# A change to a kernel

A Trainium2 kernel in Tile. Each change is traced through the code before it is run; then its result is given, and at the end why.

## The inputs

From the reference program:

~~~python
D_MODEL = 2048
BATCH = 1
SEQ = 256
DEPTH = 2
DEC_BATCH = 8
DEC_SEQ = 8
PAST_LEN = 2048
PAGE_SIZE = 128
A_HEADS = 8
A_HEAD_DIM = D_MODEL // 16
A_WIDTH = A_HEADS * A_HEAD_DIM
MOBA_BLOCK = 256
MOBA_TOPK = 3
MOBA_Q_CHUNK = 32
REL_BUCKETS = 32
REL_MAX_DIST = 128
B_HEADS = 4
B_HEAD_DIM = D_MODEL // 8
B_WIDTH = B_HEADS * B_HEAD_DIM
MLSTM_CHUNK = 64
C_WIDTH = D_MODEL
CONV_K = 3
N_EVEN = (DEPTH + 1) // 2
N_ODD = DEPTH // 2
EVEN_SPLITS = (A_WIDTH,) * 4 + (B_WIDTH,) * 5 + (B_HEADS, B_HEADS)
EVEN_IN = sum(EVEN_SPLITS)
EVEN_MIX = A_WIDTH + B_WIDTH
ODD_IN = 4 * C_WIDTH
ALPHA = (2.0 * DEPTH) ** 0.25
BETA = (8.0 * DEPTH) ** -0.25
LN_EPS = 1e-5
kernel_name = 'moba_mlstm_shortconv_deepnorm_step'
~~~

The reference program's inputs, by name, type and shape:

~~~text
x_prompt: float32 [1, 256, 2048]
x_sample: float32 [8, 8, 2048]
cache_k: float32 [1, 160, 128, 8, 128]
cache_v: float32 [1, 160, 128, 8, 128]
page_table: int32 [8, 16]
state_C: float32 [1, 8, 4, 256, 256]
state_n: float32 [1, 8, 4, 256]
state_m: float32 [1, 8, 4]
state_conv: float32 [1, 8, 2, 2048]
w_in_even: float32 [1, 2048, 9224]
w_out_even: float32 [1, 2048, 2048]
mlstm_gate_bias: float32 [1, 8]
mlstm_norm_g: float32 [1, 1024]
rel_bias: float32 [8, 32]
w_in_odd: float32 [1, 2048, 8192]
w_out_odd: float32 [1, 2048, 2048]
conv_w: float32 [1, 3, 2048]
ln_g: float32 [2, 2048]
ln_b: float32 [2, 2048]
~~~

## The kernel

This version passes the check below. Parts that the changes do not touch are left out, as marked.

~~~python
import math
from contextlib import ExitStack
import concourse.bass as bass
import concourse.tile as tile
from concourse import mybir
from concourse._compat import with_exitstack
F32 = mybir.dt.float32
F32R = mybir.dt.float32r
I32 = mybir.dt.int32
AF = mybir.ActivationFunctionType
OP = mybir.AluOpType
AX = mybir.AxisListType
# ... lines 13 to 15 left out
T = 256
NB = 8
NS = 8
N = T + NB * NS
KT = D // 128
AH = 8
BH = 4
DK = 256
NPG = 16
NPOOL = 160
NEG = -1e30
ALPHA = (2.0 * 2) ** 0.25
EPS = 1e-5
SCALE = 128 ** -0.5
EVEN_TILES = 73
N_TILES = EVEN_TILES + 16 + 64 + 16
C_ID, C_CM, C_SM, C_LT, C_OB, C_END = 0, 128, 256, 320, 384, 392
S_LG, S_LB, S_NG, S_CW, S_GB, S_M0, S_REL, S_HIST, S_END = 0, 32, 64, 72, 120, 122, 130, 138, 394
HOLD = "hold"
# ... lines 35 to 38 left out
BETWEEN = 4
SLACK = 0.1
LATE = 3.5
def _rev(ap, first, n):
    return bass.AP(tensor=ap.tensor, offset=ap.offset + first, ap=[list(ap.ap[0]), [-1, n]])
def _free(ap, off, dims):
    return bass.AP(tensor=ap.tensor, offset=ap.offset + off, ap=[list(ap.ap[0])] + [list(d) for d in dims])
class Plan:
    def __init__(self):
        self.pe = self.act = self.dve = self.dma = self.t = 0.0
    def spend(self, engine, cost):
        self.t = max(getattr(self, engine), self.t) + cost
        setattr(self, engine, self.t)
        self.t += 0.1
# ... lines 53 to 58 left out
class Metered:
    def __init__(self, plan, engine, obj, fixed, rate):
        self.__dict__.update(plan=plan, engine=engine, obj=obj, cost=(fixed, rate))
    def __getattr__(self, name):
        return self.plan.metered(self.engine, getattr(self.obj, name), *self.cost)
class Chain:
    def __init__(self, plan):
        self.plan = plan
        self.queue = []
        self.urgent = []
        self.done = set()
        self.names = set()
        self.held = False
        self.t = 0.0
    def add(self, name, gen):
        self.names.add(name)
        self.queue.append((name, gen, self.plan.t))
    def add_urgent(self, name, gen):
        self.urgent.append((name, gen, self.plan.t))
    def step(self, paced=False):
        while self.queue or self.urgent:
# ... lines 80 to 84 left out
            if paced and (t > self.plan.pe + SLACK or self.plan.dve > self.plan.pe + LATE):
                return False
            self.plan.t = t
            try:
                self.held = next(gen) is HOLD
                self.t = self.plan.t
                return True
            except StopIteration:
                self.t = self.plan.t
                self.held = False
                self.done.add(name)
                self.queue.pop(0)
        return False
    def until(self, name):
        while name not in self.done:
            assert self.queue or self.urgent, name
            self.step()
    def flush(self):
        while self.step():
            pass
@with_exitstack
def trunk_kernel(ctx, tc, x_in, kc, vc, pages, cst_in, seg_in, hot_in, small_in, c0_in, n0_in, w_in,
                 y_out, k_out, v_out, cp_out, cs_out, n_out, m_out, conv_out):
    nc = tc.nc
# ... lines 109 to 116 stand in the diff
        plan.spend("pe", 0.11)
        plan.t -= 0.1
        nc.tensor.transpose(out, in_, identity)
    ctx.enter_context(tc.manual_schedule())
    pc = ctx.enter_context(tc.tile_pool(name="pc", bufs=1))
    px = ctx.enter_context(tc.tile_pool(name="px", bufs=1))
    st = ctx.enter_context(tc.tile_pool(name="st", bufs=1))
    ps = ctx.enter_context(tc.tile_pool(name="ps", bufs=1, space=PSUM))
# ... lines 125 to 131 stand in the diff
    c_bank = lambda: bank("mC", 1)
    cst = pc.tile([128, C_END], F32, name="cst")
    small = pc.tile([128, S_END], F32, name="small")
    pt = pc.tile([1, NB * NPG], I32, name="pt")
    eps = pc.tile([128, 1], F32, name="eps")
    ones = pc.tile([128, 128], F32, name="ones")
    ident = cst[:, C_ID:C_ID + 128]
    cmask = cst[:, C_CM:C_CM + 128]
    smask = cst[:, C_SM:C_SM + 64]
    ltri = cst[:, C_LT:C_LT + 64].rearrange("p (i j) -> p i j", i=8)
    onb = cst[:, C_OB:C_OB + 8]
    Xh = px.tile([128, KT, N], F32R, name="Xh")
    Xl = px.tile([128, KT, N], F32R, name="Xl")
    M = px.tile([128, KT, N], F32, name="M")
    def split(h, l, src):
        act(h, src, AF.Copy)
        dve.tensor_tensor(l, src, h.bitcast(F32), op=OP.subtract)
    items = []
    podd = {}
    LIN = "lin"
    class Lin:
        def __init__(self, ct, post, tag=LIN, x=None, n=N):
            self.ct, self.post, self.tag, self.x, self.n, self.ps = ct, post, tag, x or even_x, n, None
# ... lines 155 to 161 stand in the diff
            self.split = split
    def lin_load(ct, half):
        def f(raw):
            nc.sync.dma_start(raw, w_in[ct, half])
        return f
    def lin_pe(lt, half):
        def f(hl, between):
            h, l = hl
            if half == 0:
                if f"post{lt.ct - 2}" in C.names:
                    C.until(f"post{lt.ct - 2}")
                lt.ps = lin_bank() if lt.tag == LIN else kv_bank()
            o = lt.ps[:, :lt.n]
            for k in range(8):
                kt = half * 8 + k
                c = slice(k * 128, k * 128 + 128)
                xh, xl = lt.x(kt)
                mm(o, lhsT=h[:, c], rhs=xh, start=kt == 0, stop=False)
                mm(o, lhsT=h[:, c], rhs=xl, start=False, stop=False)
                mm(o, lhsT=l[:, c], rhs=xh, start=False, stop=kt == KT - 1)
                if k == 3:
                    between()
        return f
    def lin_items(lt):
        return [Item(lin_load(lt.ct, half), lin_pe(lt, half), (lambda lt=lt: lt.post(lt.ps[:, :lt.n])) if half else None)
                for half in range(2)]
    def group_items(lts, step):
        out = []
        for half in range(2):
            its = [Item(lin_load(lt.ct, half), None, (lambda lt=lt: lt.post(lt.ps[:, :N])) if half else None)
                   for lt in lts]
            def pe(hls, between, half=half):
                if half == 0:
                    for lt in lts:
                        lt.ps = lin_bank() if lt.tag == LIN else kv_bank()
                for k0 in range(0, 8, step):
                    for lt, (h, l) in zip(lts, hls):
                        for k in range(k0, k0 + step):
                            kt = half * 8 + k
                            c = slice(k * 128, k * 128 + 128)
                            o = lt.ps[:, :N]
                            xh, xl = lt.x(kt)
                            mm(o, lhsT=h[:, c], rhs=xh, start=kt == 0, stop=False)
                            mm(o, lhsT=h[:, c], rhs=xl, start=False, stop=False)
                            mm(o, lhsT=l[:, c], rhs=xh, start=False, stop=kt == KT - 1)
# ... lines 207 to 210 left out
    A, B, C = Chain(plan), Chain(plan), Chain(plan)
    nc.scalar.preload_act_table_set("natural_log_exp_and_others")
    dve.memset(ones, 1.0 / D)
    dve.memset(eps, EPS)
    warm = b_bank()
    for _ in range(13):
        mm(warm[:, :128], lhsT=ones, rhs=ones, start=True, stop=True)
    def x_load(a, b):
        nc.sync.dma_start(M[:, a:b, :], x_in[:, a:b, :])
# ... lines 220 to 231 stand in the diff
    kT = p1_.tile([128, AH, N], F32, name="kT")
    vp = p1_.tile([128, 2, AH, 128], F32, name="vp")
    early = pa_.tile([128, 2048 + 128], F32, name="S", tag="S", bufs=2)
    hot = early[:32, 0:1024]
    rel = dr.tile([8, 512], F32, name="rel")
    def bias_rows():
        r = b_bank()
        mm(r[:8, :512], lhsT=small[:32, S_REL:S_REL + 8], rhs=hot[:, :512], start=True, stop=True)
        yield HOLD
# ... lines 241 to 249 stand in the diff
            act(qT[:, h, :], p[:, :T], AF.Copy)
            dve.tensor_copy(qs[:, h, :], p[:, T:])
        return f
    k_seen = [0]
# ... lines 254 to 261 stand in the diff
    def post_v(h):
        def f(p):
            if h >= 2:
                B.until(f"v{h - 2}")
            v = p1_.tile([128, N], F32, name="vstage", tag="vstage", bufs=2)
            act(v, p, AF.Copy)
            nc.gpsimd.dma_start(v_out[h], v)
            B.add(f"v{h}", v_natural(h, v))
        return f
    def v_natural(h, v):
        yield
        t = b_bank()
        transpose(t[:, 0:128], v[:, 0:128], ident)
        transpose(t[:, 128:256], v[:, 128:256], ident)
        transpose(t[:64, 256:384], v[:, 256:320], ident)
# ... lines 277 to 285 stand in the diff
        act(out, out, AF.Exp, scale=-1.0)
        act(out, out, AF.Ln, bias=1.0)
        yield
        dve.scalar_tensor_tensor(out, p, 0.0, out, op0=OP.min, op1=OP.subtract)
        yield
        act(out if last is None else last, out, AF.Exp)
        yield
    def gate_tile():
        return podd["p"].tile([128, N], F32, name="sg", tag="sg", bufs=2) if podd else pa_.tile([128, N], F32, name="sg", tag="sg")
    def post_ga(h):
        def g(p):
            sg = gate_tile()
            yield from sigmoid(p, sg)
            dve.tensor_tensor(M[:, h, :], p, sg, op=OP.mult)
            B.add(f"attn{h}", prompt_head(h))
        return lambda p: C.add(f"post{cga[h]}", g(p))
    def prompt_head(h):
        bt = p1_.tile([128, 256], F32, name="bt", tag="bt", bufs=2)
        nc.gpsimd.dma_start(bt, bass.AP(tensor=rel.tensor, offset=rel.offset + 512 * h, ap=[[1, 128], [1, 256]]))
        s = b_bank()
        mm(s[:, 0:128], lhsT=qT[:, h, 0:128], rhs=kT[:, h, 0:128], start=True, stop=True)
        mm(s[:, 128:384], lhsT=qT[:, h, 128:256], rhs=kT[:, h, 0:256], start=True, stop=True)
        yield HOLD
        S = p1_.tile([128, 384], F32, name="pS", tag="pS")
        st4 = p1_.tile([128, 8], F32, name="st4", tag="st4", bufs=2)
        dve.scalar_tensor_tensor(S[:, 0:128], s[:, 0:128], SCALE, _rev(bt, 127, 128), op0=OP.mult, op1=OP.add)
        dve.scalar_tensor_tensor(S[:, 128:384], s[:, 128:384], SCALE, _rev(bt, 255, 256), op0=OP.mult, op1=OP.add)
        dve.tensor_reduce(st4[:, 0:1], S[:, 0:128], axis=AX.X, op=OP.max, negate=True)
        dve.tensor_reduce(st4[:, 1:2], S[:, 128:384], axis=AX.X, op=OP.max, negate=True)
        yield
        act(S[:, 0:128], S[:, 0:128], AF.Exp, bias=st4[:, 0:1], accum_out=st4[:, 2:3])
        act(S[:, 128:384], S[:, 128:384], AF.Exp, bias=st4[:, 1:2], accum_out=st4[:, 3:4])
        yield
        dve.reciprocal(st4[:, 4:6], st4[:, 2:4])
        dve.tensor_scalar(S[:, 0:128], S[:, 0:128], st4[:, 4:5], None, op0=OP.mult)
        dve.tensor_scalar(S[:, 128:384], S[:, 128:384], st4[:, 5:6], None, op0=OP.mult)
        yield
        t = b_bank()
        for j in range(3):
            transpose(t[:, j * 128:j * 128 + 128], S[:, j * 128:j * 128 + 128], ident)
        yield HOLD
        P = p1_.tile([128, 384], F32, name="pP", tag="pP")
        act(P, t[:, :384], AF.Copy)
        yield
        o = b_bank()
        mm(o[:, 0:256], lhsT=vp[:, 0, h, :], rhs=P[:, 0:256], start=True, stop=False, skip_group_check=True)
        mm(o[:, 128:256], lhsT=vp[:, 1, h, :], rhs=P[:, 256:384], start=False, stop=True, skip_group_check=True)
# ... lines 333 to 431 stand in the diff
        wi = w.rearrange("p (i j) -> p i j", i=8)
        wi2 = w2.rearrange("p (i j) -> p i j", i=8)
        gj = G[:, None, :].to_broadcast([128, 8, 8])
        gi = G[:, :, None].to_broadcast([128, 8, 8])
        dve.tensor_tensor(wi, gj, gi, op=OP.is_gt)
        dve.tensor_tensor(wi2, gj, gi, op=OP.is_equal)
        dve.tensor_tensor(wi2, wi2, ltri, op=OP.mult)
        dve.tensor_tensor(w, w, w2, op=OP.add)
        dve.tensor_reduce(r[:, 0:8], wi, axis=AX.X, op=OP.add)
        dve.tensor_scalar(r[:, 8:16], r[:, 0:8], 2.5, NEG, op0=OP.is_ge, op1=OP.mult)
        yield
        dve.tensor_reduce(r[:, 16:20], S[:, :1024].rearrange("p (n k) -> p n k", n=4), axis=AX.X, op=OP.max)
        yield
        dve.tensor_reduce(r[:, 20:24], S[:, 1024:2048].rearrange("p (n k) -> p n k", n=4), axis=AX.X, op=OP.max)
        yield
        dve.tensor_reduce(r[:, 24:25], S[:, 2048:2112], axis=AX.X, op=OP.max)
        dve.tensor_tensor(r[:, 16:24], r[:, 16:24], r[:, 8:16], op=OP.add)
        dve.tensor_reduce(r[:, 25:26], r[:, 16:25], axis=AX.X, op=OP.max, negate=True)
        dve.tensor_scalar(r[:, 32:40], r[:, 8:16], r[:, 25:26], None, op0=OP.add)
        yield
        for n in range(8):
            act(S[:, n * 256:n * 256 + 256], S[:, n * 256:n * 256 + 256], AF.Exp, bias=r[:, 32 + n:33 + n],
                accum_out=r[:, 40 + n:41 + n])
            if n % 2:
                yield
# ... lines 457 to 553 stand in the diff
    written = {}
    qm, km = {}, {}
    def open_mlstm():
        B.flush()
        p1.__exit__(None, None, None)
        ml.pool = tc.tile_pool(name="p2", bufs=1)
        ml.p = ml.pool.__enter__()
        ml.ST = ml.p.tile([128, 448], F32, name="dt", tag="dt")[:, 0:N]
        ml.seg = ml.p.tile([128, 3, DK], F32, name="hn", tag="hn").rearrange("p j d -> p (j d)")[0:4, 0:2 * N]
        ml.n0 = ml.p.tile([128, BH, 2, NB], F32, name="n0")
# ... lines 564 to 571 left out
        ml.ks = ml.p.tile([128, DK], F32R, name="kws")
        ml.vs = ml.p.tile([128, 2, DK], F32R, name="vms")
# ... lines 574 to 576 left out
        ml.on = ml.p.tile([128, 8], F32R, name="on")
        act(ml.on, onb, AF.Copy)
# ... lines 579 to 581 left out
    def post_gate(p):
        P2 = ml.p
        g6 = M[:, 10:16, :]
# ... lines 585 to 587 left out
        act(gi, p[0:4], AF.Identity, bias=small[0:4, S_GB:S_GB + 1])
        act(gf, p[32:36], AF.Identity, bias=small[0:4, S_GB + 1:S_GB + 2])
        dve.scalar_tensor_tensor(t, gf, -1.0, gf, op0=OP.mult, op1=OP.max)
        yield
        act(t, t, AF.Exp, scale=-1.0)
        act(t, t, AF.Ln, bias=1.0)
        yield
        dve.scalar_tensor_tensor(lf, gf, 0.0, t, op0=OP.min, op1=OP.subtract)
        dve.tensor_tensor_scan(bb, ml.seg[:, 0:N], lf, 0.0, op0=OP.mult, op1=OP.add)
        a = ml.ST[0:4, :]
        dve.tensor_tensor(a, gi, bb, op=OP.subtract)
# ... lines 599 to 601 left out
        s8 = lambda ap, o: _free(ap, T + o, [[8, 8]])
        dve.tensor_tensor(s8(am, 0), s8(a, 0), m0, op=OP.max)
        dve.tensor_tensor_scan(Mx, ml.seg[:, N:2 * N], am, NEG, op0=OP.add, op1=OP.max)
# ... lines 605 to 695 left out
    def mlstm_head(hd):
# ... lines 697 to 753 left out
        for j, (c, n) in enumerate(TOK):
# ... lines 755 to 761 left out
            else:
                mm(o, lhsT=dt[:64, 384:448], rhs=vn[:64, 2, :257], start=True, stop=False, skip_group_check=True)
                for kt in range(2):
                    mm(t[:64, 256:257], lhsT=ml.qn[:, kt, :], rhs=vn[:, 0, 256:257], start=False, stop=False,
                       skip_group_check=True)
# ... lines 767 to 797 left out
        act(rs, var, AF.Ln, bias=eps)
        act(rs, rs, AF.Exp, scale=-0.5)
# ... lines 800 to 903 left out
        act(y, var, AF.Ln, bias=eps)
        act(y, y, AF.Exp, scale=-0.5)
# ... lines 906 to 919 left out
        its[0].before = fn
# ... lines 921 to 925 left out
    ct = 0
# ... lines 927 to 931 left out
    cq, ck, cv, cga = take(8), take(8), take(8), take(8)
# ... lines 933 to 938 left out
    def first_load(raw):
        begun.append(raw)
        if len(begun) == 3:
            for kind, a, b in START:
                if kind == "x":
                    x_load(a, b)
                else:
                    c = slice(512 * b, 512 * b + 512)
                    nc.sync.dma_start(begun[a][:, c], w_in[cq[a], 0][:, c])
    def first_split(h, l, raw):
        begun.append((h, l, raw))
        if len(begun) == 6:
            for kind, a, b in START:
                if kind == "x":
                    x_split(a, b)
                else:
                    c = slice(512 * b, 512 * b + 512)
                    split(*(t[:, c] for t in begun[3 + a]))
    def load_8(raw, load=lin_load(cq[0], 1)):
        x_load(8, 12)
        load(raw)
    def load_12(raw, load=lin_load(cq[2], 1)):
        load(raw)
        x_load(12, 16)
        for t, src in ((small, small_in), (pt, pages), (hot, hot_in), (cst, cst_in)):
            nc.sync.dma_start(t, src)
    items += group_items(first[:3], 4)
    for it in items[:3]:
        it.load, it.split = first_load, first_split
    items[3].load, items[3].split = load_8, lambda *t: (x_split(8, 12), split(*t))
    items[5].load, items[5].split = load_12, lambda *t: (split(*t), x_split(12, 16))
    for lt in first[3:]:
        items += lin_items(lt)
    lh = []
    for h, c in enumerate(ck):
        lh += lin_items(Lin(c, post_k(h)))
    for h in range(AH):
        lh += lin_items(Lin(cv[h], post_v(h)))
        lh += lin_items(Lin(cga[h], post_ga(h)))
    def first_gate(p):
        open_mlstm()
        C.add(f"post{g_ct}", post_gate(p))
    g_ct = take(1)[0]
    lh += lin_items(Lin(g_ct, first_gate))
    for step in MLSTM_ORDER:
        for n, c in enumerate(take(6 if step[0] == "h" else 4)):
            i = int(step[1])
            if step[0] == "h":
                lh += lin_items(Lin(c, (post_qm, post_km, post_vm)[n // 2](i, n % 2)))
# ... lines 988 to 1000 stand in the diff
    used = 2
    free = len(lh) - TAIL
    head, n_head = HEAD
# ... lines 1004 to 1017 stand in the diff
        items += lh[used:max(goal, used)]
# ... lines 1019 to 1025 stand in the diff
    items[-1].pre = last_half
    def to_out_even():
        for n in (8, 10, 12):
            split_x(n, n + 2)
            C.step()
        C.flush()
        split_x(14, 16)
        ml.pool.__exit__(None, None, None)
        pa.__exit__(None, None, None)
        g = tc.tile_pool(name="po", bufs=1)
# ... lines 1036 to 1044 left out
        act(X2["eye"], ident, AF.Copy)
        act(X2["minus"], ones, AF.Copy, scale=-1.0)
        for ft in range(4):
            residual_load(ft)
        for i, o in enumerate((S_LG, S_LB)):
            split(X2["h"][:, :, N + i], X2["l"][:, :, N + i], small[:, o:o + KT])
    X2 = {}
    class Late:
        def tile(self, *a, **k):
            return podd["p"].tile(*a, **k)
    late = Late()
    xr = {}
    def residual_load(ft):
        if ft < KT:
            xr[ft] = late.tile([128, N], F32, name="xr", tag="xr", bufs=5)
            nc.gpsimd.dma_start(xr[ft], x_in[:, ft, :])
    make = ln_tile(0, late, residual_load, lambda ft: xr[ft])
    lts = [Lin(c, make(ft), "kv") for ft, c in enumerate(take(16))]
    its = []
    for lt in lts:
        its += lin_items(lt)
    items += mark_before(its, to_out_even)
    def ln_even():
        yield from ln_finish(late)
        nc.scalar.preload_act_table_set("silu_and_others")
        B.done.add("stats")
    def to_odd():
        B.add("ln", ln_even())
# ... lines 1073 to 1091 left out
    def post_xin(ft):
        def f(p):
# ... lines 1094 to 1098 left out
            dve.scalar_tensor_tensor(U[:, 2:258], t[:, :T], a, c[:, :T], op0=OP.subtract, op1=OP.mult)
            dve.scalar_tensor_tensor(_free(U, 260, [[10, 8], [1, 8]]), s3(t[:, T:]), a, s3(c[:, T:]),
                                     op0=OP.subtract, op1=OP.mult)
            w = lambda k: small[:, S_CW + 16 * k + ft:S_CW + 16 * k + ft + 1]
            y = late.tile([128, 336], F32, name="yc", tag="yc", bufs=2)
            act(y, U[:, 0:336], AF.Identity, scale=w(0))
# ... lines 1105 to 1107 left out
            act(ncv[:, ft, 0:2], U[:, 256:258], AF.Copy)
            act(ncv[:, ft, 2:18].rearrange("p (b k) -> p b k", b=8), _free(U, 266, [[10, 8], [1, 2]]), AF.Copy)
# ... lines 1110 to 1113 left out
    def post_g(ft):
        def f(p):
# ... lines 1116 to 1118 left out
            act(sg, t, AF.Silu, scale=-1.0, bias=a)
            dve.scalar_tensor_tensor(sg[:, :T], sg[:, :T], -1.0, y[:, :T], op0=OP.mult, op1=OP.mult)
            dve.scalar_tensor_tensor(s3(sg[:, T:]), s3(sg[:, T:]), -1.0, _free(y, 258, [[10, 8], [1, 8]]),
# ... lines 1122 to 1124 left out
    def post_b(ft):
        def f(p):
            sg = odd.pop(("m", ft))
            t, a = normed(p)
            dve.scalar_tensor_tensor(sg, t, a, sg, op0=OP.subtract, op1=OP.mult)
            split(Xh[:, ft, :], Xl[:, ft, :], sg)
            ln_norm(ft, ln.mean, ln.y)
            ln_affine(0, ft, M[:, ft, :])
        return f
    lts = []
    for ft in range(KT):
        for kind in (post_c, post_xin, post_g, post_b):
            lts.append(Lin(take(1)[0], kind(ft), "kv", x=odd_x, n=N + 2))
    its = []
    for lt in lts:
        its += lin_items(lt)
    items += mark_before(its, to_odd)
    make = ln_tile(1, late, lambda ft: None, lambda ft: M[:, ft, :])
    for ft, c in enumerate(take(16)):
        its = lin_items(Lin(c, make(ft), "kv"))
        if ft == 0:
            its[0].before = B.flush
        if ft == KT - 1:
# ... lines 1148 to 1179 stand in the diff
        C.step(True)
        B.step(True)
        A.step(True)
    def posts():
        nonlocal pending
        again = []
        for f, t in pending:
            plan.t = t
            f = f()
            if callable(f):
                again.append((f, plan.t))
        pending = again
# ... lines 1192 to 1197 stand in the diff
            posts()
            posts()
            plan.t = plan.pe
            it.before()
        if it.pre:
            plan.t = plan.pe
            it.pre()
        while n_split < i + g:
            ahead(i + g)
        plan.t = max(ready[i + n] for n in range(g))
        if g > 1:
# ... lines 1209 to 1222 stand in the diff
        f()
    finish = ln_finish(late)
    next(finish)
    total, sh, sl = (late.tile([128, N], t, name=n, tag=n) for n, t in (("lst", F32), ("lsh", F32R), ("lsl", F32R)))
    dve.tensor_tensor(total, ln.s[:, 0, :], M[:, KT - 1, :], op=OP.add)
    split(sh, sl, total)
    for _ in finish:
        pass
    split(X2["h"][:, KT - 1, :N], X2["l"][:, KT - 1, :N], M[:, KT - 1, :])
    banks = [kv_bank, kv_bank, kv_bank, lin_bank, lin_bank, c_bank, a_bank, b_bank]
    for ft in range(KT):
        t = banks[ft % 8]()[:, :N]
        mm(t, lhsT=X2["eye"], rhs=X2["h"][:, ft, :N], start=True, stop=False)
        mm(t, lhsT=X2["eye"], rhs=X2["l"][:, ft, :N], start=False, stop=False)
        mm(t, lhsT=X2["minus"], rhs=sh, start=False, stop=False)
        mm(t, lhsT=X2["minus"], rhs=sl, start=False, stop=True)
        o = M[:, ft, :]
# ... lines 1240 to 1244 left out
        else:
            act(o, o, AF.Identity, scale=g, bias=b)
        nc.sync.dma_start(y_out[ft], o)
    podd["g"].__exit__(None, None, None)
def _bucket(d):
# ... lines 1250 to 1252 left out
    large = 16 + (np.log(nf / np.float32(16)) / np.float32(math.log(128 / 16)) * np.float32(16)).astype(np.int32)
    return np.where(n < 16, n, np.minimum(large, 31))
def _constants():
# ... lines 1256 to 1259 left out
    cst[:, C_CM:C_CM + 128] = np.where(i[:, None] <= i[None, :], 0.0, NEG)
    j = np.arange(64)
    ok = (j[:, None] // 8 == j[None, :] // 8) & (j[:, None] <= j[None, :])
    cst[:64, C_SM:C_SM + 64] = np.where(ok, 0.0, NEG)
# ... lines 1264 to 1270 left out
    hot[:, 512:] = np.where(d < 0, NEG, 0.0)
# ... lines 1272 to 1277 left out
def _tiles(w, cols, rows=range(KT)):
# ... lines 1279 to 1283 left out
def kernel(x_prompt, x_sample, cache_k, cache_v, page_table, state_C, state_n, state_m, state_conv,
# ... lines 1285 to 1292 left out
    kc = np.ascontiguousarray(
        np.asarray(cache_k)[0].reshape(NPOOL, 128, 2, 4, 128).transpose(0, 2, 4, 3, 1).reshape(NPOOL, 2, 128, 512))
    vc = np.ascontiguousarray(np.asarray(cache_v)[0].reshape(NPOOL, 128, 1024))
# ... lines 1296 to 1353 left out
~~~

## The check

Each version is built for the chip and then run in the instruction-level simulator with its race detector on. The run must end, and the outputs must be finite and agree with the reference within bounds. A version can fail by a data race, a semaphore race, a deadlock, NaN or inf, wrong values, a read of memory that it has not written, or a refusal by the build. The simulator fills memory that was never written with NaN and refuses most reads of bytes that still belong to an earlier tile. Tile gives a tile its slot at its first write; tiles of one tag take their slots in the order in which the code first writes them, while other ready work may be reordered; a deadlock over slots is found when the kernel is built. The race detector takes semaphore waits and drains, with what follows from them, as order. Queue order serves between TensorE's matmuls and transposes, except in the row-tile case below; on another engine it does not order a compute instruction's write after an earlier compute instruction's read, whatever the distance. It also counts as data races, when nothing orders them, two engines on one PSUM bank and 32-partition quadrant, reads included; two matmuls from different row tiles of one tiling mode into one bank and quadrant; and two Pool instructions in which different Q7 cores both read or both write the same 16 partitions, the cores being counted from each operand's start partition. A wait on an engine's compute instruction covers its earlier compute instructions. Most reads of SBUF or PSUM bytes last written under another tensor's name are refused, padding included.

## Change 1, to the kernel above

~~~diff
--- before.py
+++ after.py
@@ -109,8 +109,8 @@
     plan = Plan()
     act = plan.metered("act", nc.scalar.activation, 0.07, 0.00086)
     dve = Metered(plan, "dve", nc.vector, 0.06, 0.00105)
-    def mm(out, lhsT, rhs, **k):
-        plan.spend("pe", math.prod(rhs.shape[1:]) * (4 if rhs.dtype == F32 else 1) / 2400)
+    def mm(out, lhsT, rhs, passes=4, **k):
+        plan.spend("pe", math.prod(rhs.shape[1:]) * (passes if rhs.dtype == F32 else 1) / 2400)
         plan.t -= 0.1
         nc.tensor.matmul(out, lhsT=lhsT, rhs=rhs, **k)
     def transpose(out, in_, identity):
@@ -125,7 +125,8 @@
     dr = ctx.enter_context(tc.tile_pool(name="dr", bufs=1, space=DRAM))
     def bank(tag, bufs, shape=(128, 512)):
         return ps.tile(list(shape), F32, name=tag, tag=tag, bufs=bufs)
-    lin_bank = lambda: bank("lin", 2)
+    def lin_bank():
+        t = bank("lin", 2); print("   linbank", t.tensor.name if hasattr(t,"tensor") else t); return t
     kv_bank = lambda: bank("kv", 3)
     a_bank = lambda: bank("mA", 1)
     b_bank = lambda: bank("mB", 1)
@@ -155,7 +156,7 @@
     def even_x(kt):
         return Xh[:, kt, :], Xl[:, kt, :]
     class Item:
-        def __init__(self, load, pe, post=None, before=None, pre=None):
+        def __init__(self, load, pe, post=None, before=None, pre=None, split=split):
             self.load, self.pe, self.post = load, pe, post
             self.before, self.pre = before, pre
             self.group = 1
@@ -220,12 +221,13 @@
     pa = tc.tile_pool(name="pa", bufs=1)
     pa_ = pa.__enter__()
     qs = pa_.tile([128, AH, 64], F32, name="qs")
-    ks = pa_.tile([128, AH, 2, 64], F32R, name="ks")
-    vs = pa_.tile([128, AH * 128], F32R, name="vs")
-    qpad = [pa_.tile([128, AH, 128], F32R, name=f"qpad{i}") for i in range(2)]
-    dt15 = pa_.tile([128, 136], F32, name="dt15")
-    for q in qpad:
-        nc.gpsimd.memset(q.bitcast(F32), 0.0)
+    ks = pa_.tile([128, AH, 64], F32, name="ks")
+    vs = pa_.tile([64, AH * 128], F32, name="vs")
+    qp = pa_.tile([128, AH, 4, 32], F32, name="qp")
+    dt15 = pa_.tile([128, 2, 136], F32, name="dt15")
+    om = pa_.tile([128, 12], F32, name="om")
+    nc.gpsimd.memset(qp, 0.0)
+    nc.gpsimd.memset(om, NEG)
     p1 = tc.tile_pool(name="p1", bufs=1)
     p1_ = p1.__enter__()
     qT = M[:, 8:16, 0:T]
@@ -241,9 +243,13 @@
         row = early[:8, 1024:1536]
         dve.tensor_tensor(row, r[:8, :512], hot[:8, 512:1024], op=OP.add)
         nc.gpsimd.dma_start(rel, row)
-        for b2 in range(2):
-            nc.gpsimd.dma_start(dt15[64 * b2:64 * b2 + 64],
-                                bass.AP(tensor=rel.tensor, offset=rel.offset + 120, ap=[[512, 8], [1, 8], [1, 136]]))
+        for hf in range(2):
+            for j in range(4):
+                nc.gpsimd.dma_start(dt15[32 * j:32 * j + 32, hf, :],
+                                    bass.AP(tensor=rel.tensor, offset=rel.offset + 512 * (4 * hf + j) + 120,
+                                            ap=[[0, 4], [1, 8], [1, 136]]))
+        dve.tensor_tensor(om[:, 4:8], onb[:, 0:4], onb[:, 4:8], op=OP.add)
+        dve.tensor_scalar(om[:, 4:8], om[:, 4:8], 1.0, -NEG, op0=OP.subtract, op1=OP.mult)
         yield
     def post_q(h):
         def f(p):
@@ -254,8 +260,7 @@
     def post_k(h):
         def f(p):
             act(kT[:, h, :], p, AF.Copy)
-            act(ks[:, h, 0, :], p[:, T:], AF.Copy)
-            dve.tensor_tensor(ks[:, h, 1, :], p[:, T:], ks[:, h, 0, :].bitcast(F32), op=OP.subtract)
+            dve.tensor_copy(ks[:, h, :], p[:, T:])
             nc.gpsimd.dma_start(k_out[h], kT[:, h, :])
             k_seen[0] += 1
         return f
@@ -277,9 +282,7 @@
         yield HOLD
         c = slice(h * 128, h * 128 + 128)
         act(vp[:, :, h, :], t[:, :256].rearrange("p (j d) -> p j d", j=2), AF.Copy)
-        act(vs[:64, c], t[:64, 256:384], AF.Copy)
-        yield HOLD
-        dve.tensor_tensor(vs[64:128, c], t[:64, 256:384], vs[:64, c].bitcast(F32), op=OP.subtract)
+        dve.tensor_copy(vs[:, c], t[:64, 256:384])
         yield
     def sigmoid(p, out, last=None):
         act(out, p, AF.Abs)
@@ -333,99 +336,77 @@
         yield HOLD
         dve.tensor_tensor(M[:, h, 0:T], o[:, 0:256], M[:, h, 0:T], op=OP.mult)
         yield
-    class Pair:
-        pass
-    pairs = [Pair() for _ in range(NB // 2)]
+    class Unit:
+        def __init__(self, n):
+            self.n, self.quad, self.half = n, n // 2, n % 2
+            self.kps, self.PT = {}, {}
+    units = [Unit(n) for n in range(4)]
+    pv_groups = [0]
     def page(b, j):
         return nc.sync.value_load(pt[0:1, b * NPG + j:b * NPG + j + 1], min_val=0, max_val=NPOOL - 1)
-    k_page = {}
-    def k_load(b, blk, half):
+    def k_load(u, blk, b4):
         def f(raw):
             r = raw.rearrange("p (g f) -> p g f", g=2)
-            if half == 0:
-                k_page[b, blk] = [page(b, 2 * blk + j) for j in range(2)]
-            for j, n in enumerate(k_page[b, blk]):
-                nc.sync.dma_start(r[:, j, :], kc[bass.ds(n, 1), half].rearrange("o p f -> (o p) f"))
+            for j in range(2):
+                n = page(4 * u.quad + b4, 2 * blk + j)
+                nc.sync.dma_start(r[:, j, :], kc[bass.ds(n, 1), u.half].rearrange("o p f -> (o p) f"))
         return f
-    def v_load(b, j):
+    def v_load(u, b4, pp):
         def f(raw):
-            nc.sync.dma_start(raw, vc[bass.ds(page(b, j), 1)].rearrange("o p f -> (o p) f"))
+            r = raw.rearrange("p (g f) -> p g f", g=2)
+            for j in range(2):
+                n = page(4 * u.quad + b4, 2 * pp + j)
+                nc.sync.dma_start(r[:, j, :], vc[bass.ds(n, 1), :, 512 * u.half:512 * u.half + 512]
+                                  .rearrange("o p f -> (o p) f"))
         return f
-    def k_start(p):
-        pr = pairs[p]
-        if p:
-            A.until(f"own{p - 1}")
-        for b2 in range(2):
-            b = 2 * p + b2
-            src = qs[:, :, 8 * b:8 * b + 8]
-            hi = _free(qpad[b2], 64 * b2, [[136, 8], [1, 8]])
-            lo = _free(qpad[b2], 64 * (1 - b2), [[136, 8], [1, 8]])
-            act(hi, src, AF.Copy)
-            dve.tensor_tensor(lo, src, hi.bitcast(F32), op=OP.subtract)
-    def k_own(p):
-        pr = pairs[p]
+    def k_start(quad):
+        for b in range(4):
+            c = 8 * b
+            src = qs[:, :, 32 * quad + c:32 * quad + c + 8]
+            if b % 2:
+                act(qp[:, :, b, c:c + 8], src, AF.Copy)
+            else:
+                dve.tensor_copy(qp[:, :, b, c:c + 8], src)
+    def k_own(u):
         o = a_bank()
-        for b2 in range(2):
-            b = 2 * p + b2
-            for h in range(AH):
-                mm(o[:, 16 * b2:16 * b2 + 16], lhsT=qpad[b2][:, h, :], rhs=ks[:, h, :, 8 * b:8 * b + 8],
-                   start=h == 0, stop=h == 7)
-        yield HOLD
-        t = pa_.tile([128, 32], F32, name="town", tag="town")
-        for b2 in range(2):
-            b = 2 * p + b2
-            hi, lo = slice(64 * b2, 64 * b2 + 64), slice(64 - 64 * b2, 128 - 64 * b2)
-            act(t[hi, 0:16], o[lo, 16 * b2:16 * b2 + 16], AF.Copy, scale=SCALE)
-        yield HOLD
-        for b2 in range(2):
-            b = 2 * p + b2
-            hi = slice(64 * b2, 64 * b2 + 64)
-            c = slice(2048 + 8 * b, 2056 + 8 * b)
-            dve.scalar_tensor_tensor(t[hi, 16:32], o[hi, 16 * b2:16 * b2 + 16], SCALE, t[hi, 0:16],
-                                     op0=OP.mult, op1=OP.add)
-            dve.tensor_tensor(t[hi, 0:8], t[hi, 16:24], t[hi, 24:32], op=OP.add)
-            dve.tensor_tensor(pr.S[hi, c], t[hi, 0:8], _rev(dt15[hi], 7, 8), op=OP.add)
-        yield
-    def k_item(p, b2, blk, half):
-        b = 2 * p + b2
-        pr = pairs[p]
-        def pe(hl, between):
-            if half == 0:
-                pr.kps[b2, blk] = kv_bank()
-            kps = pr.kps[b2, blk]
+        for j in range(4):
+            h = 4 * u.half + j
+            mm(o[32 * j:32 * j + 32, :64], lhsT=qs[:, h, 32 * u.quad:32 * u.quad + 32], rhs=ks[:, h, :], passes=2,
+               start=True, stop=True)
+        yield HOLD
+        w = u.S[:, 2048:2112].rearrange("p (b k) -> p b k", b=8)
+        d = dt15[:, u.half, :]
+        bias = bass.AP(tensor=d.tensor, offset=d.offset + 7, ap=[list(d.ap[0]), [0, 8], [-1, 8]])
+        dve.scalar_tensor_tensor(w, o[:, :64].rearrange("p (b k) -> p b k", b=8), SCALE, bias, op0=OP.mult, op1=OP.add)
+        m = om[:, 4 - 4 * u.quad:12 - 4 * u.quad]
+        dve.tensor_tensor(w, w, m[:, :, None].to_broadcast([128, 8, 8]), op=OP.add)
+        yield
+    def k_item(u, blk, b4):
+        def pe(raw, between):
+            if b4 == 0:
+                u.kps[blk] = kv_bank()
+            o = u.kps[blk]
+            v = raw.rearrange("p (g h k) -> p g h k", g=2, h=4)
             for j in range(4):
-                h = 4 * half + j
-                for n, part in enumerate(hl):
-                    v = part.rearrange("p (g h k) -> p g h k", g=2, h=4)[:, :, j, :]
-                    mm(kps[:, :256], lhsT=qpad[b2][:, h, :], rhs=v, start=half + j + n == 0,
-                       stop=half == 1 and j == 3 and n == 1)
+                mm(o[32 * j:32 * j + 32, :256], lhsT=qp[:, 4 * u.half + j, b4, :], rhs=v[:, :, j, :],
+                   passes=2, start=b4 == 0, stop=b4 == 3)
         def post():
-            kps = pr.kps[b2, blk]
-            hi, lo = slice(64 * b2, 64 * b2 + 64), slice(64 - 64 * b2, 128 - 64 * b2)
-            t = pa_.tile([128, 256], F32, name="tk", tag="tk", bufs=2)
-            act(t[hi], kps[lo, :256], AF.Copy, scale=SCALE)
-            def add():
-                dve.scalar_tensor_tensor(
-                    pr.S[hi, blk * 256:blk * 256 + 256], kps[hi, :256], SCALE, t[hi],
-                    op0=OP.mult, op1=OP.add, accum_out=pr.G[hi, blk:blk + 1])
-                if b2 == 1 and blk == 7:
-                    start_softmax(p)
-            return add
+            act(u.S[:, blk * 256:blk * 256 + 256], u.kps.pop(blk)[:, :256], AF.Identity, scale=SCALE,
+                accum_out=u.G[:, blk:blk + 1])
+            if blk == 7:
+                A.add(f"softmax{u.n}", softmax(u))
         def pre():
-            if (b2, blk, half) == (0, 0, 0):
-                pr.S = pa_.tile([128, 2048 + 128], F32, name="S", tag="S", bufs=2)
-                pr.G = pa_.tile([128, 8], F32, name="G", tag="G", bufs=2)
-                dve.memset(pr.S[:, 2048:2112], NEG)
-            if (p, b2, blk, half) == (0, 1, 6, 0) or p and (b2, blk, half) == (0, 0, 0):
+            if (blk, b4) == (0, 0):
+                u.S = pa_.tile([128, 2048 + 128], F32, name="S", tag="S", bufs=2)
+                u.G = pa_.tile([128, 8], F32, name="G", tag="G", bufs=2)
+            if (u.n, blk, b4) == (0, 7, 0) or u.n and (blk, b4) == (0, 0):
                 assert k_seen[0] == AH
-                A.add_urgent(f"own{p}", k_own(p))
-        return Item(k_load(b, blk, half), pe, post if half else None, pre=pre)
-    def start_softmax(p):
-        A.add(f"softmax{p}", softmax(p))
-    def softmax(p):
-        pr = pairs[p]
-        S, G = pr.S, pr.G
-        dve.tensor_tensor(S[:, 1920:2048], S[:, 1920:2048], _rev(dt15, 135, 128), op=OP.add)
+                A.add_urgent(f"own{u.n}", k_own(u))
+        return Item(k_load(u, blk, b4), pe, post if b4 == 3 else None, pre=pre, split=False)
+    def softmax(u):
+        S, G = u.S, u.G
+        d = dt15[:, u.half, :]
+        dve.tensor_tensor(S[:, 1920:2048], S[:, 1920:2048], _rev(d, 135, 128), op=OP.add)
         w = pa_.tile([128, 64], F32, name="w", tag="w")
         w2 = pa_.tile([128, 64], F32, name="w2", tag="w2")
         r = pa_.tile([128, 64], F32, name="r", tag="r")
@@ -457,97 +438,79 @@
         act(S[:, 2048:2112], S[:, 2048:2112], AF.Exp, bias=r[:, 25:26], accum_out=r[:, 48:49])
         yield
         dve.tensor_reduce(r[:, 49:50], r[:, 40:49], axis=AX.X, op=OP.add)
-        dve.reciprocal(r[:, 50:51], r[:, 49:50])
-        dve.tensor_copy(S[:, 2112:2176], S[:, 2048:2112])
-        pr.rinv = pa_.tile([128, 2], F32, name="rinv", tag="rinv", bufs=2)
-        for b2 in range(2):
-            for o in (0, 64):
-                dve.tensor_copy(pr.rinv[o:o + 64, b2:b2 + 1], r[64 * b2:64 * b2 + 64, 50:51])
-        yield
-        for b2 in range(2):
-            for g in range(4):
-                yield from p_group(p, b2, g)
-            t = a_bank()
-            c = slice(64 * b2, 64 * b2 + 64)
-            transpose(t[:, :64], S[c, 2048:2176], ident[c, c])
-            yield HOLD
-            PO = pa_.tile([128, 128], F32R, name="PO", tag="PO", bufs=2)
-            act(PO[:, 0:64], t[:, :64], AF.Copy)
-            yield HOLD
-            dve.tensor_tensor(PO[:, 64:128], t[:, :64], PO[:, 0:64].bitcast(F32), op=OP.subtract)
-            pr.PT[b2, 4] = PO
-            A.done.add(f"pt{p}.{b2}.4")
-            yield
-    def p_group(p, b2, g):
-        pr = pairs[p]
-        while 4 * b2 + g >= pr.pv_done + 3:
+        u.rinv = pa_.tile([128, 2], F32, name="rinv", tag="rinv", bufs=2)
+        dve.reciprocal(u.rinv[:, 0:1], r[:, 49:50])
+        dve.tensor_scalar(S[:, 2048:2112], S[:, 2048:2112], u.rinv[:, 0:1], None, op0=OP.mult)
+        yield
+        for g in range(4):
+            yield from p_group(u, g)
+        t = a_bank()
+        transpose(t[:64, :128], S[:, 2048:2112], ident)
+        yield HOLD
+        u.PO = pa_.tile([64, 128], F32, name="PO", tag="PO", bufs=2)
+        act(u.PO, t[:64, :128], AF.Copy)
+        A.done.add(f"po{u.n}")
+        yield
+    def p_group(u, g):
+        while 4 * u.n + g >= pv_groups[0] + 3:
             yield
         t = a_bank()
-        rows = slice(64 * b2, 64 * b2 + 64)
         for j in range(4):
             c = (4 * g + j) * 128
-            transpose(t[:, j * 64:j * 64 + 64], pr.S[rows, c:c + 128], ident[rows, rows])
-        yield HOLD
-        PT = pa_.tile([128, 4, 128], F32R, name="PT", tag="PT", bufs=3)
-        tv = t[:, :256].rearrange("p (j c) -> p j c", c=64)
-        act(PT[:, :, 0:64], tv, AF.Copy)
-        yield HOLD
-        dve.tensor_tensor(PT[:, :, 64:128], tv, PT[:, :, 0:64].bitcast(F32), op=OP.subtract)
-        pr.PT[b2, g] = PT
-        A.done.add(f"pt{p}.{b2}.{g}")
-        yield
-    def v_item(p, g, b2, j):
-        b = 2 * p + b2
-        pg = 4 * g + j
-        pr = pairs[p]
+            transpose(t[:, j * 128:j * 128 + 128], u.S[:, c:c + 128], ident)
+        yield HOLD
+        PT = pa_.tile([128, 4, 128], F32, name="PT", tag="PT", bufs=3)
+        act(PT, t.rearrange("p (j c) -> p j c", c=128), AF.Copy)
+        u.PT[g] = PT
+        A.done.add(f"pt{u.n}.{g}")
+        yield
+    def v_item(u, g, b4, pp):
         def pre():
-            if pg == 15 and p + b2 == 0:
-                C.until(f"post{cga[-1]}")
-                B.until("v7")
-            if pg == 0:
-                pr.v[b2] = [kv_bank() for _ in range(2)]
-            if j == 0:
-                A.until(f"pt{p}.{b2}.{g}")
-            if pg == 15:
-                A.until(f"pt{p}.{b2}.4")
-        def pe(hl, between):
-            w = pr.PT[b2, g][:, j, :]
-            for hf in range(2):
-                for n, part in enumerate(hl):
-                    mm(pr.v[b2][hf], lhsT=w, rhs=part[:, hf * 512:hf * 512 + 512], start=pg == 0 and n == 0, stop=False)
-            if pg == 15:
-                for hf in range(2):
-                    mm(pr.v[b2][hf], lhsT=pr.PT[b2, 4], rhs=vs[:, hf * 512:hf * 512 + 512], start=False, stop=True)
-            if j == 3:
-                pr.pv_done += 1
+            if (g, b4, pp) == (0, 0, 0):
+                u.v = kv_bank()
+            if (b4, pp) == (0, 0):
+                A.until(f"pt{u.n}.{g}")
+            if (g, b4, pp) == (3, 3, 1):
+                if u.n == 0:
+                    C.until(f"post{cga[-1]}")
+                    B.until("v7")
+                A.until(f"po{u.n}")
+        def pe(raw, between):
+            r = raw.rearrange("p (g f) -> p g f", g=2)
+            for n in range(2):
+                for j in range(4):
+                    mm(u.v[32 * j:32 * j + 32, 128 * b4:128 * b4 + 128],
+                       lhsT=u.PT[g][:, 2 * pp + n, 32 * j:32 * j + 32], rhs=r[:, n, 128 * j:128 * j + 128], passes=2,
+                       start=g == b4 == pp == n == 0, stop=g == 3 and pp == n == 1, skip_group_check=True)
+            if b4 == 3 and pp == 1:
+                pv_groups[0] += 1
         def post():
-            if pg == 15:
-                v_evac(p, b2)
-        return Item(v_load(b, pg), pe, post, pre=pre)
-    def v_evac(p, b2):
-        b = 2 * p + b2
-        pr = pairs[p]
-        if b:
-            A.until(f"out{b - 1}")
-        O = pa_.tile([128, AH * 128], F32, name="O", tag="O")
-        for hf in range(2):
-            act(O[:, hf * 512:hf * 512 + 512], pr.v[b2][hf], AF.Identity, scale=pr.rinv[:, b2:b2 + 1])
-        A.add_urgent(f"out{b}", v_out_task(b, O))
-    def v_out_task(b, O):
-        yield
-        for hf in range(2):
-            t = a_bank()
-            for j in range(4):
-                c = (4 * hf + j) * 128
-                transpose(t[:, j * 128:j * 128 + 128], O[:, c:c + 128], ident)
-            yield HOLD
-            u = pa_.tile([128, 4, 8], F32, name="u", tag="u", bufs=2)
-            act(u, _free(t, 64 + 32 * hf, [[136, 4], [1, 8]]), AF.Copy)
-            yield HOLD
-            dve.tensor_tensor(u, _free(t, 32 * hf, [[136, 4], [1, 8]]), u, op=OP.add)
-            m = M[:, 4 * hf:4 * hf + 4, T + 8 * b:T + 8 * b + 8]
-            dve.tensor_tensor(m, m, u, op=OP.mult)
-            yield
+            if u.n:
+                A.until(f"out{u.n - 1}")
+            O = pa_.tile([128, 4, 128], F32, name="O", tag="O")
+            act(O, u.v.rearrange("p (b d) -> p b d", b=4), AF.Identity, scale=u.rinv[:, 0:1])
+            A.add_urgent(f"out{u.n}", v_out_task(u, O))
+        return Item(v_load(u, b4, 2 * g + pp), pe, post if (g, b4, pp) == (3, 3, 1) else None, pre=pre, split=False)
+    def v_out_task(u, O):
+        yield
+        t = a_bank()
+        for j in range(4):
+            h = 4 * u.half + j
+            mm(t[:, 32 * j:32 * j + 32], lhsT=vs[:, h * 128:h * 128 + 128], rhs=u.PO[:, 32 * j:32 * j + 32],
+               start=True, stop=True)
+        yield HOLD
+        own = pa_.tile([128, 4, 32], F32, name="u", tag="u")
+        act(own, t[:, :128].rearrange("p (j c) -> p j c", j=4), AF.Copy)
+        yield
+        t = a_bank()
+        for b in range(4):
+            transpose(t[:, b * 128:b * 128 + 128], O[:, b, :], ident)
+        yield HOLD
+        o4 = own.rearrange("p j (b q) -> p j b q", b=4)
+        dve.tensor_tensor(o4, _free(t, 0, [[32, 4], [136, 4], [1, 8]]), o4, op=OP.add)
+        m = M[:, 4 * u.half:4 * u.half + 4, T + 32 * u.quad:T + 32 * u.quad + 32]
+        dve.tensor_tensor(m, m, own, op=OP.mult)
+        yield
     class ML:
         pass
     ml = ML()
@@ -988,13 +951,10 @@
             else:
                 lh += lin_items(Lin(c, (post_om, post_gm)[n % 2](2 * i + n // 2, c)))
     assert ct == EVEN_TILES
-    for pr in pairs:
-        pr.PT, pr.kps, pr.v = {}, {}, {}
-        pr.pv_done = 0
     segs = {}
-    for p in range(NB // 2):
-        segs["K", p] = [k_item(p, b2, blk, half) for b2 in range(2) for blk in range(8) for half in range(2)]
-        segs["V", p] = [v_item(p, g, b2, j) for b2 in range(2) for g in range(4) for j in range(4)]
+    for u in units:
+        segs["K", u.n] = [k_item(u, blk, b4) for blk in range(8) for b4 in range(4)]
+        segs["V", u.n] = [v_item(u, g, b4, pp) for g in range(4) for b4 in range(4) for pp in range(2)]
     order = [it for s in ("K0", "K1", "V0", "K2", "V1", "K3", "V2", "V3") for it in segs[s[0], int(s[1])]]
     lh[1].pre = lambda: (posts(), k_start(0), B.add("bias", bias_rows()))
     items += lh[:2]
@@ -1004,14 +964,13 @@
     for n, it in enumerate(order):
         if n == 32:
             items += lh[used:used + BETWEEN]
-            items[-BETWEEN].pre = lambda: k_start(1)
             used += BETWEEN
-        if n in (80, 144, 208, 224, 240) and items[-1].post is order[n - 1].post and used < len(lh):
+        if n in (80, 144, 208, 240) and items[-1].post is order[n - 1].post and used < len(lh):
             items.append(lh[used])
             used += 1
-        if n in (88, 152):
+        if n == 92:
             old = it.pre
-            it.pre = lambda old=old, p=n // 64 + 1: (old(), k_start(p))
+            it.pre = lambda old=old: (old(), k_start(1))
         items.append(it)
         done = n + 1
         goal = head * done // n_head if done < n_head else head + (free - head) * (done - n_head) // (len(order) - n_head)
@@ -1019,7 +978,7 @@
         used = max(goal, used)
     items += lh[used:]
     def last_half():
-        A.until(f"out{NB - 1}")
+        A.until("out3")
         B.flush()
         C.flush()
         split_x(0, 8)
@@ -1148,32 +1107,38 @@
             its[0].before = lambda: nc.scalar.preload_act_table_set("natural_log_exp_and_others")
         items += its
     assert ct == N_TILES
-    RAW, HL = 5, 5
-    n_load = n_split = 0
-    pe_done = 0
+    RAW, HL, AHEAD = 9, 4, 14
+    n_load = n_split = splits = used_up = 0
     raws, hls = {}, {}
-    loaded, ready, ended = {}, {}, {}
+    loaded, ready, freed, ended = {}, {}, {}, {}
     pending = []
     def ahead(limit):
-        nonlocal n_load, n_split
+        nonlocal n_load, n_split, splits
         while True:
             moved = False
-            if n_load < len(items) and n_load < n_split + RAW:
+            if n_load < len(items) and (n_load < RAW or n_load - RAW in freed):
                 raws[n_load] = st.tile([128, 1024], F32, name="raw", tag="raw", bufs=RAW)
                 items[n_load].load(raws[n_load])
-                plan.dma = max(plan.dma, ready.get(n_load - RAW, 0.0) + 2.0) + 1.5
+                plan.dma = max(plan.dma, freed.get(n_load - RAW, 0.0) + 2.0) + 1.5
                 loaded[n_load] = plan.dma + 0.9
                 n_load += 1
                 moved = True
-            elif n_split < min(len(items), limit) and n_split < pe_done + HL and n_split < n_load:
-                h = st.tile([128, 1024], F32R, name="sh", tag="sh", bufs=HL)
-                l = st.tile([128, 1024], F32R, name="sl", tag="sl", bufs=HL)
-                plan.t = max(loaded[n_split], ended.get(n_split - HL, 0.0))
-                items[n_split].split(h, l, raws.pop(n_split))
-                ready[n_split] = plan.t
-                hls[n_split] = (h, l)
-                n_split += 1
-                moved = True
+            elif n_split < n_load and n_split < limit:
+                if not items[n_split].split:
+                    hls[n_split] = raws.pop(n_split)
+                    ready[n_split] = loaded[n_split]
+                    n_split += 1
+                    moved = True
+                elif splits < used_up + HL:
+                    h = st.tile([128, 1024], F32R, name="sh", tag="sh", bufs=HL)
+                    l = st.tile([128, 1024], F32R, name="sl", tag="sl", bufs=HL)
+                    plan.t = max(loaded[n_split], ended.get(splits - HL, 0.0))
+                    items[n_split].split(h, l, raws.pop(n_split))
+                    ready[n_split] = freed[n_split] = plan.t
+                    hls[n_split] = (h, l)
+                    n_split += 1
+                    splits += 1
+                    moved = True
             if not moved:
                 return
     def stages():
@@ -1192,6 +1157,7 @@
     ahead(HL)
     i = 0
     while i < len(items):
+        print("item", i, "lin" if items[i].split else "kv", nc.next_id() if hasattr(nc,"next_id") else "", "n_load", n_load, "n_split", n_split, splits, used_up)
         it = items[i]
         g = it.group
         if it.before:
@@ -1209,14 +1175,17 @@
             it.pe([hls.pop(i + n) for n in range(g)], stages)
         else:
             it.pe(hls.pop(i), stages)
-        pe_done = i
-        for n in range(g):
-            ended[i + n] = plan.pe
         end = plan.pe
         stages()
         posts()
-        ahead(i + HL)
-        pe_done = i + g
+        if it.split:
+            for n in range(g):
+                ended[used_up + n] = end
+            ahead(i + AHEAD)
+            used_up += g
+        else:
+            freed[i] = end
+            ahead(i + AHEAD)
         pending += [(items[i + n].post, end) for n in range(g) if items[i + n].post]
         i += g
     for f, t in pending:
~~~

### Trace

1. The hunks, in diff order.
- `mm` gains `passes`, which only scales the planned PE cost.
- `lin_bank` prints and still takes tag "lin", 2 buffers.
- `Item` gains `split=split`.
- `ks`, `vs`, `qp`, `dt15` and `om` replace the hi/lo tiles. Two Pool memsets cover `qp` and `om`.
- `bias_rows` fills `dt15` with 8 DMAs and builds `om[:, 4:8]`.
- `post_k` and `v_natural` each make one fp32 copy.
- `Pair` becomes `Unit`. `k_item`, `k_own`, `softmax`, `p_group`, `v_item` and `v_out_task` are rewritten on tags S, G, PT, PO, O, u, rinv and the kv and mA banks.
- The order list has new hook points (`n == 92`, no 224).
- `RAW, HL, AHEAD = 9, 4, 14`, with a new `ahead` and new accounting, plus a print per item.

2. Is `dt15` right? Partition 32j+8b+q, half hf, reads `rel` from 512*(4*hf+j)+120 with `[[0,4],[1,8],[1,136]]`, so element m is 120+q+m of head 4hf+j. The `bias` AP starts at 7 with steps `[0,8],[-1,8]`, so every batch sees elements 7..0. That agrees with the removed `_rev(dt15[hi], 7, 8)`.

3. Is `om` right? `(x - 1.0) * 1e30` gives 0 or -1e30. Quad 0 takes columns 4:12 (mask, then NEG). Quad 1 takes 0:8 (NEG, then mask). This needs `onb` on partitions 64..127 to repeat the batch pattern, and the lines that fill C_OB are left out. The F32R tiles `ml.on`, `ml.ks` and `ml.vs` all span 128 partitions, which suggests a repeated pattern but does not prove it. A sum of -2e30 stays finite.

4. K path. `k_start` writes `qp[:, :, b, 8b:8b+8]`. The other columns are zero from the memset. In `k_item`, b4=0 starts and b4=3 stops; output rows 32j..32j+31 are one quadrant each, so each start clears only its own bits. N=256 and M=32 are legal, and both operands are fp32. `k_start(1)` runs at order item 92. K1 ended at 63 and K2 begins at 96, so quad 0's stationary data is used up first. `own` reads `qs`, not `qp`.

5. V path. Bits: `start=g == b4 == pp == n == 0` fires once per j. The later b4 column ranges find their bits clear and overwrite, as the Trainium skill's PSUM page describes for disjoint columns. Page number: load 2*(2g+pp)+j equals PT index 4g+2pp+n. The diagonal of the transposes is b*128+32j+8b+q = 32j+136b+q, exactly `[[32,4],[136,4],[1,8]]`. The `M` slice of 4 heads by 32 tokens agrees. The own part contracts 64 tokens of `vs` with `PO`; both have 64 partitions and are written.

6. Slots in the units.
- S has 2: early, u0, u1 (early's), u2 (u0's). V0 forces `po0` before K2; V1 forces `po1` before K3.
- PT: m=4n+g proceeds only with `pv_groups` >= m-2, so group m-3 has been consumed.
- PO2 is written during V2, after out0 was forced at V1's end. O waits on `out{n-1}`.
- kv has 3: `u.v` plus one or two K banks. These close.

7. Space. `st` goes from 5+10 tiles to 9+8 of 4 KiB, +8192 bytes. `pa` loses 24480 bytes of old tiles and gains about 14960, so about 1.3 KiB is freed while `pa` is open. After `pa` closes the extra 8 KiB stands against pool "po", whose tiles are mostly left out. No total can be formed.

8. The rings in Python order. At the start 9 loads are issued, then splits 0..3. Group 0 ends with used_up=0, so nothing more is split, and then used_up=3. Item 3 needs n_split 6: splits 4 and 5 are below 7. Split s takes the slot of s-4, whose matmuls are already emitted. For a raw page, `freed[i]` is set after its `pe`, so load i+9 follows. `while n_split < i + g` always makes progress. The raw, sh and sl rings close.

9. Which lin banks depend on pacing? "lin" has two buffers, so Lin m, in first-write order, needs a bank that an earlier Lin has freed. In the stretch v0, ga0, v1, ga1, ga1 takes ga0's bank or v1's, whichever is free. The guard is `if f"post{lt.ct - 2}" in C.names`, but ct of ga1 minus 2 is `cv[7]`, never in C.names. ga0's bank is read until the last `dve.tensor_tensor(M[:, h, :], p, sg, ...)` of generator `g`, several `C.step`s after its post. Those steps have to be emitted before ga1's first matmul, or at least not behind work that waits for it; only pacing arranges it. If ga1's matmul comes earlier in PE while both banks are held, and the readers come later behind work that needs PE to go on, slot and reader wait on each other.

10. What does the new loop do to that pacing? `C.step(True)` returns False when t > plan.pe + 0.1. Raw pages give one `stages()` per item, since `between` is not called in `k_item` or `v_item`. In the old code item n was loaded ahead and split only once `n_split < pe_done + HL`, with plan.t = max(loaded, ended), so close to plan.pe. Now load n is issued when item n-9 frees it, and planned `loaded` is freed+2.0+1.5+0.9 = pe+4.4 for a raw page. With `AHEAD` 14 and four split slots (about ten mixed items) the split may be emitted at once, with `plan.t = loaded[n_split]`. `spend` then sets plan.act to about pe+5.3.

11. Consequence by hand. An item averages about 1.7 us of planned PE time (0.85 for a page, 3.2 for a Lin half). After an act step the chain's t is about pe+5, so it is refused for roughly three items. Later splits push plan.act ahead again. The sigmoid chain has several alternating act and dve steps, so about nine or ten items. From one gate's second half to the next gate's first half lie two v halves and the interleaved pages, about seven items for later pairs. HEAD and TAIL are left out, so the exact gap is not seen, but the old margin is gone and no `until` covers it.

12. Other PSUM accesses: `post_q`-style act then dve on one bank are ordered by tracked dependencies. The K=64 matmuls of `v_out_task` all use one row tile, and their bank is read before its next use. The prints touch no instruction.

13. Weighing. The attention arithmetic, written bits and unit rings hold. The open risks are `onb`'s upper rows, the "po" space, and the lin bank whose release depends on a planned clock that the deep lookahead now pushes ahead. The last is the strongest: a later gate's matmul would be emitted before the reads of the bank it reuses, a cycle found at build. The forecast is a deadlock over slots, with a clean pass as the alternative.

Verdict before the run: it deadlocks (chance of passing: 30 in 100).

### Result

The version deadlocked.

~~~text
DeadlockException: Deadlock detected!
Tile lin_3073 (needed by I-3074, InstMatmult from kernel.py::115) is waiting for a slot of tag 'lin' (without tag= or offset=, a tile's tag is its name) of pool 'ps' (bufs=2); all of that tag's slots are held by lin_2470, lin_2904.
Tile sh_3134 (needed by I-3136, InstActivation from kernel.py::57) is waiting for a slot of tag 'sh' (without tag= or offset=, a tile's tag is its name) of pool 'st' (bufs=4); all of that tag's slots are held by sh_2839, sh_2899, sh_2985, sh_3021.
Tile raw_3222 (needed by I-3223, InstDMACopy from kernel.py::166) is waiting for a slot of tag 'raw' (without tag= or offset=, a tile's tag is its name) of pool 'st' (bufs=9); all of that tag's slots are held by raw_2818, raw_2878, raw_2934, raw_2964, raw_3030, raw_3051, raw_3111, raw_3113, raw_3186.
If the tiles on a line above must be live at the same time, raise bufs= for their tag or give some of them another tag.
  line 1306, in kernel: with tile.TileContext(nc) as tc:
~~~

## Trying a fix

Step 9 names it: likely lin_2470 is one gate's bank, lin_2904 the next gate's, and lin_3073 the following v tile's. I-3074 precedes the old gate's last reads. sh_3134 and raw_3222 queue behind that. The guard must wait for `cga[h - 1]`, one tile number back.

~~~diff
--- before.py
+++ after.py
@@ -170,6 +170,7 @@
             h, l = hl
             if half == 0:
-                if f"post{lt.ct - 2}" in C.names:
-                    C.until(f"post{lt.ct - 2}")
+                prev = lt.ct - (1 if lt.ct in cga else 2)
+                if f"post{prev}" in C.names:
+                    C.until(f"post{prev}")
                 lt.ps = lin_bank() if lt.tag == LIN else kv_bank()
             o = lt.ps[:, :lt.n]
~~~

Each gate now emits the previous gate's sigmoid and product before its first matmul, so none of the previous gate's reads of its bank stands behind that matmul. The mLSTM tiles keep distance 2, which matches their consecutive order. `C.until` touches neither chain A nor B, and no tile grows. Left open are the "po" space with 17 tiles of 4 KiB in `st`, the upper rows of `onb`, and another wait that pacing alone arranged. Chance of passing: 72 in 100.

The patched version passed the check.

The run confirms that waiting for `cga[h - 1]` ends the deadlock; the patched version was not run on a chip. The patch cures the fault by waiting on the slot's real holder and gives up the pacing's freedom at that point. A `pre` on each gate's first item could hold the same wait. The tile roles were marked likely, and that `take` hands out consecutive numbers, so that `cga[h] - 1` is `cga[h - 1]`, rests on left-out lines. "`C.until` touches neither chain A nor B" is false: `g` ends in `B.add(f"attn{h}", prompt_head(h))`.

## Why change 1 failed

The rule comes from the message: "lin" has `bufs=2`, so while two tiles hold its slots a third waits until every access to one of them has finished. The guard counts weight columns instead of banks, and for a later cga[h] it names cga[h-2]. The guard is old. In the passing kernel, pacing with `HL` 5 and splits planned close to PE likely let the chain end in time (not run apart).

On a chip. The build stops while the instructions are being ordered, so no program exists and nothing reaches a chip.

The trace in hindsight. Step 9 decided it, and the patched version, which changes nothing but that guard, passed. Step 10's remark that pages do not call `between` marks no change: the removed `k_item` and `v_item` did not call it either, so it does not explain the altered pacing; the new lookahead and planned times likely do. The recounts agree: raw and split tiles go from 15 to 17, or +8192 bytes; the tiles of `pa` that change go from 24480 to 14960 bytes; a freed raw slot is planned as loaded at +4.4 at the earliest, since `plan.dma` may already stand later. Steps 10 and 11 rest partly on estimates (ten mixed items, 1.7 on average, seven items between gates), since `HEAD`, `TAIL` and part of `Chain.step` are left out; the result supports their direction, not their figures. Step 3's doubt on the upper rows of `onb` and step 7's on space in "po" are closed for the check by the patched version, which keeps both.

To carry over. When a change alters lookahead or interleaving in a hand-ordered kernel, check for each rotating tag, in PSUM or SBUF, that the last uses of the tile whose slot the next tile is to take are emitted before the next tile's first write, or at least not behind work that waits for that write. Where a guard is meant to ensure this, check that the number it computes reaches that tile.
